# A change to a kernel

A Trainium2 kernel in raw Bass. Each change is traced through the code before it is run; then its result is given, and at the end why.

## The inputs

From the reference program:

~~~python
D_MODEL = 1024
BATCH = 1
SEQ = 256
DEPTH = 2
D_MIX = D_MODEL
RET_HEADS = 4
RET_HEAD_DIM = 128
RET_WIDTH = RET_HEADS * RET_HEAD_DIM
RET_CHUNK = 128
GDN_HEADS = 4
GDN_HEAD_DIM = 128
GDN_WIDTH = GDN_HEADS * GDN_HEAD_DIM
GDN_CHUNK = 64
CONV_K = 5
D_FF = 2816
MEM_LEN = 256
XATTN_HEADS = 4
XATTN_HEAD_DIM = D_MODEL // XATTN_HEADS
ROPE_BASE = 10000.0
NORM_EPS = 1e-6
N_SUBLAYERS = 4
IN_COLS = 4 * RET_WIDTH + 4 * GDN_WIDTH + 4 * GDN_HEADS
IN_SPLITS = (RET_WIDTH, 2 * RET_WIDTH, 3 * RET_WIDTH, 4 * RET_WIDTH,
             4 * RET_WIDTH + 3 * GDN_WIDTH, 4 * RET_WIDTH + 4 * GDN_WIDTH,
             4 * RET_WIDTH + 4 * GDN_WIDTH + 2 * GDN_HEADS)
DEPTH_2 = 1
SSM_EXPAND = 2
SSM_D_INNER = SSM_EXPAND * D_MODEL
SSM_HEAD_DIM = 64
SSM_N_HEADS = SSM_D_INNER // SSM_HEAD_DIM
SSM_N_GROUPS = 4
SSM_D_STATE = 128
SSM_CONV = 4
SSM_CHUNK = 128
SSM_CONV_DIM = SSM_D_INNER + 2 * SSM_N_GROUPS * SSM_D_STATE
ATT_HEAD_DIM = 128
ATT_HEADS_PER_GROUP = 4
def setup_inputs(seed=0):
    out = dict(first_inputs(seed))
    for name, value in second_inputs(seed + 1).items():
        if name != "x":
            out[name + "_2"] = value
    return out
def setup_inputs(seed=0):
    import zlib
    import numpy as np
    out = dict(_drawn_inputs(seed))
    spreads = {}
    factors = {'gdn_norm': 3.676,
     'norm_mix_2': 3.123,
     'b_gate_2': 22.393,
     'conv_b_2': 8.0,
     'd_skip_2': 30.528,
     'ssm_norm_2': 5.119,
     'norm_ffn_2': 3.335}
    for name, (base, spread) in spreads.items():
        noise = np.random.default_rng([zlib.crc32(name.encode()), seed]).standard_normal(out[name].shape)
        drawn = base * np.exp(spread * noise) if base else spread * noise
        out[name] = __import__('jax').numpy.asarray(drawn.astype(out[name].dtype))
    for name, factor in factors.items():
        out[name] = (out[name] * factor).astype(out[name].dtype)
    return out
~~~

## The kernel

This version passes the check below. Parts that the changes do not touch are left out, as marked.

~~~python
from contextlib import ExitStack
import numpy as np
import concourse.bass as bass
from concourse import mybir
F32 = mybir.dt.float32
F32R = mybir.dt.float32r
I32 = mybir.dt.int32
AF = mybir.ActivationFunctionType
ALU = mybir.AluOpType
AX = mybir.AxisListType.X
P = 128
SEQ = 256
NT = SEQ // P
D = 1024
# ... lines 15 to 17 left out
DEPTH = 2
HEADS = 4
EPS = 1e-6
# ... lines 21 to 23 left out
LAYER_UNITS = 102
FFN_UNITS = 3 * CH
SECOND_UNITS = 93
N_UNITS = DEPTH * LAYER_UNITS + SECOND_UNITS
SSM_HEADS, SSM_GROUPS = 32, 4
ROWS_LAYER = 9
N_ROWS = DEPTH * ROWS_LAYER + 5
TWO_PI = 2.0 * np.pi
BASE, LEVELS = 16, 3
# ... lines 33 to 38 left out
C_LEN = 1064
# ... lines 40 to 88 left out
    def count(self, name, k=1):
        self.n[name] = self.n.get(name, 0) + k
        return self.n[name]
# ... lines 92 to 95 left out
def build(nc, a, out):
    ctx = ExitStack()
    with ctx:
# ... lines 99 to 104 left out
        sems = Sems()
# ... lines 106 to 115 left out
        inverse = [nc.alloc_sbuf_tensor_at(f"inverse{i}", [P, 16, P], F32, offset=u_base + 8192 * i) for i in range(2)]
        mT_parts = sb("memT", [P, 2, KT, SEQ], F32R)
        mT = [mT_parts[:, i] for i in range(2)]
# ... lines 119 to 122 left out
        rows = sb("rows", [P, 3, D])
        cst = sb("cst", [P, C_LEN])
        lvl = sb("lvl", [P, 2 * LEVELS * P], mybir.dt.bfloat16)
        msk4 = sb("msk4", [P, 4, P], mybir.dt.bfloat16)
        small = sb("small", [P, 488])
        st = sb("st", [P, 64])
# ... lines 129 to 157 left out
        posi = view(13360, 256).bitcast(I32)
        turns, angle = view(13616, 256), view(13872, 256)
        lvl_f32 = view(14128, 2 * LEVELS * P)
        ub = view(6192, NT, D)
# ... lines 162 to 222 left out
        ysb = view(13568, NT, D)
# ... lines 224 to 234 left out
        Z_DT, Z_AL, Z_DS, Z_CW, Z_CB, Z_BG, Z_WD = 0, 32, 64, 96, 192, 216, 232
        Z_LEN = 488
        b2 = DEPTH * LAYER_UNITS
# ... lines 238 to 256 left out
        def _(sp):
            p = Prog(sp)
            sp.dma_start(x[:, 0, :], a["x"][:, 0, :]).then_inc(sems["x_in0"], 16)
            sp.dma_start(cst[:, 0:P], a["cst"][:, 0:P]).then_inc(sems["ident_in"], 16)
            for n in range(2):
                for half in range(2):
                    k = slice(half * UNIT // 2, (half + 1) * UNIT // 2)
                    sp.dma_start(raw[n][:, k], a["w"][n][:, k]).then_inc(sems[f"raw_{('first', 'landed')[half]}{n}"], 16)
# ... lines 265 to 273 stand in the diff
                sp.dma_start(raw[n % LAND][:], a["w"][n]).then_inc(sems[f"raw_landed{n % LAND}"], 16)
            for t in range(NT):
                sp.wait_ge(sems["out_ready"], t + 1)
                sp.dma_start(out[0, t * P:(t + 1) * P, :], x[:, t, :]).then_inc(sems["stored"], 16)
            sp.wait_ge(sems["stored"], 16 * NT)
        @block.gpsimd
        def _(pool):
            p = Prog(pool)
            def masks_of(l):
                for h in range(HEADS):
# ... lines 284 to 288 left out
                    m = lvl[:, (l - FIRST_LEVEL) * 2 * P:(l - FIRST_LEVEL + 1) * 2 * P].rearrange("p (a d) -> p a d", a=2)
                    pool.tensor_tensor(LM[h].rearrange("p (a b) d -> p a b d", a=2), LT[h].rearrange("p (a b) d -> p a b d", a=2),
                                       m[:, :, None, :].to_broadcast((P, 2, 2, P)), ALU.mult).then_inc(sems["level"], 1)
# ... lines 292 to 295 left out
            mix0 = [L * LAYER_UNITS + FFN_UNITS for L in range(DEPTH)]
            for n in range(N_UNITS):
# ... lines 298 to 300 left out
                for c in range(0, UNIT, UNIT // 4):
                    k = slice(c, c + UNIT // 4)
                    r = pool.tensor_tensor(wlo[n % LAND][:, k], raw[n % LAND][:, k], whi[n % RING][:, k].bitcast(F32),
# ... lines 304 to 317 stand in the diff
                if n - 19 in mix0:
                    masks_of(LAST_LEVEL)
                if n - 20 in mix0:
                    score_masks()
        @block.scalar
        def _(act):
            p = Prog(act)
            state = {"split": 0, "row": 0}
            def fn(o, i, f, **k):
                return act.activation(o, i, f, **k)
            def split(k=1):
                for _ in range(k):
                    n = state["split"]
                    if n >= N_UNITS:
# ... lines 332 to 336 left out
                    fn(whi[s][:], raw[b][:], AF.Copy).then_inc(sems["w_hi"], 1)
                    state["split"] += 1
            def split_to(u):
                split(max(0, min(u + RING, N_UNITS) - state["split"]))
            def row():
                r = state["row"]
                if r < N_ROWS:
                    if r == 0:
                        act.dma_start(rows[0:1, 0, :], a["rows"][0:1, :]).then_inc(sems["row_landed0"], 16)
                    else:
                        act.dma_start(rows[:, r % 3, :], a["rows"][r:r + 1, :].to_broadcast((P, D)))\
                            .then_inc(sems[f"row_landed{r % 3}"], 16)
# ... lines 349 to 351 left out
            def root(o, i, n, eps=None):
                act.drain()
                return fn(o, i, AF.Sqrt, scale=1.0 / n, bias=st[:, 60:61] if eps is None else eps)
            def sum_root(t, c0, n, eps, ready, done, source, parts=(0, 1)):
                for h in parts:
                    ready(h)
                    r = fn(junk[:, h * 512:(h + 1) * 512], source(h), AF.Square,
# ... lines 359 to 369 stand in the diff
                def rows_ready(h):
                    if 2 * t + h < 3:
                        act.wait_ge(sems["rows_done"], p.count("rows_done"))
                    else:
                        act.wait_ge(sems["unit_done"], last + 1)
                sum_root(t, 40, D * half * half, st[:, 60:61] if half == 1.0 else st[:, 61:62],
                         rows_ready, "rms_post", lambda h: bank[2 * t + h][:, :], parts)
            def pre_root(t):
# ... lines 378 to 380 left out
                sum_root(t, 48, D, st[:, 60:61], x_ready, "rms_pre", lambda h: x[:, t, h * 512:(h + 1) * 512])
            def first_root(t):
                act.wait_ge(sems[f"x_in{t}"], 16)
                fn(junk, x[:, t, :], AF.Square, accum_out=st[:, 48 + t:49 + t])
                root(st[:, 54 + t:55 + t], st[:, 48 + t:49 + t], D).then_inc(sems["rms_pre"], 1)
            def first_split(n, halves_of=(0, 1)):
                for half in halves_of:
# ... lines 388 to 390 left out
                    fn(whi[n][:, k], raw[n][:, k], AF.Copy).then_inc(sems[("w_hi_half", "w_hi")[half]], 1)
            def u_hi(t):
                for h in range(2):
                    b = 4 + 2 * t + h
                    act.wait_ge(sems[f"act_bank{b}"], p.count(f"act_bank{b}"))
                    fn(uT[0][:, 4 * h:4 * h + 4, t * P:(t + 1) * P], bank[b][:, :].rearrange("p (a b) -> p a b", a=4), AF.Copy)\
# ... lines 397 to 411 left out
            def hi_parts(dst, banks, n0=0):
                for n, b in enumerate(banks, n0):
                    act.wait_ge(sems[f"act_bank{b}"], p.count(f"act_bank{b}"))
                    fn(dst[0][:, 2 * n:2 * n + 2, :], bank[b][:, :].rearrange("p (a b) -> p a b", a=2), AF.Copy)\
                        .then_inc(sems["hi_part"], 1)
# ... lines 417 to 430 left out
            def chunk_by_token(u0, c):
# ... lines 432 to 446 left out
                fn(h_slot(c, 0), bank[b[0]][:, :].rearrange("p (a b) -> p a b", a=2), AF.Copy).then_inc(sems["h_hi"], 1)
# ... lines 448 to 451 left out
            def chunk_by_rows(u0, c, memory):
                act.wait_ge(sems["unit_done"], u0 + 3 * c)
                fn(gate_low, halves(4, 1), AF.Copy).then_inc(sems["gate_low"], 1)
# ... lines 455 to 461 left out
                fn(up_low, halves(6, 1), AF.Copy).then_inc(sems["up_low"], 1)
# ... lines 463 to 466 left out
                fn(h_slot(c, 0), halves(6, 0), AF.Copy).then_inc(sems["h_hi"], 1)
# ... lines 468 to 470 left out
            def rotary_tables():
# ... lines 472 to 477 left out
                fn(cosT[:, :], cosT[:, :], AF.Copy, scale=-2.0, bias=1.0).then_inc(sems["trig"], 1)
            def memory_roots():
                act.wait_ge(sems["mem_in"], p.count("mem_in", 16))
                for t in range(NT):
                    fn(junk[:, :], memx[:, t, :], AF.Square, accum_out=st[:, t:t + 1])
                    root(st[:, t:t + 1], st[:, t:t + 1], D).then_inc(sems["mem_rms"], 1)
            def memory_scaled(t, b0):
                act.wait_ge(sems["mem_recip"], p.count("mem_recip"))
                for h in range(2):
                    fn(bank[b0 + h][:, :], memx[:, t, h * 512:(h + 1) * 512], AF.Identity, scale=st[:, t:t + 1])\
                        .then_inc(sems["mem_raw"], 1)
            def memory_hi(t, b0):
                for h in range(2):
                    b = b0 + h
                    act.wait_ge(sems[f"act_bank{b}"], p.count(f"act_bank{b}"))
                    fn(mT[0][:, 4 * h:4 * h + 4, t * P:(t + 1) * P], bank[b][:, :].rearrange("p (a b) -> p a b", a=4), AF.Copy)\
                        .then_inc(sems["mem_hi"], 1)
            for L in range(DEPTH):
# ... lines 496 to 519 left out
                def tok_out(j, b):
# ... lines 521 to 525 left out
                    fn(rv[:, j, :], bank[b][:, :], AF.Copy).then_inc(sems["tok_out"], 1)
                    split_to(u + 1)
                def gate_pair(u, o):
# ... lines 529 to 532 left out
                        else:
                            act.wait_ge(sems["unit_done"], u + 2)
                        fn(osb[:, t, o:o + 512], bank[(0, 7)[t]][:, :], AF.Silu).then_inc(sems["tok_out"], 1)
# ... lines 536 to 542 stand in the diff
                tok_out(1, 1)
                for h in range(HEADS):
                    act.wait_ge(sems["ret_arg"], p.count("ret_arg"))
# ... lines 546 to 554 left out
                for j in range(6):
                    act.wait_ge(sems["unit_done"], m0 + 2 + j + 1)
                    for i in range(2):
                        c = S_CV + 5 * (2 * j + i) + 2
                        r = fn(cout[:, 2 * j + i, :], bank[2 + j][:, i * SEQ:(i + 1) * SEQ], AF.Identity,
                               scale=small[:, c:c + 1])
# ... lines 561 to 571 left out
                for j in range(4):
                    o = sq[:, 2 * j:2 * j + 2, :]
                    fn(o, o, AF.Exp, scale=-0.5).then_inc(sems["l2_scale"], 1)
                fn(st[:, 32:40], small[:, S_AL:S_AL + 8], AF.Exp)
                act.wait_ge(sems["gate_in"], p.count("gate_in"))
                fn(gat[:, :, 8:16], gat[:, :, 8:16], AF.Exp, scale=-1.0)
                fn(gat[:, :, 16:24], gat[:, :, 16:24], AF.Exp, scale=-1.0)
                act.drain()
                fn(gat[:, :, 8:16], gat[:, :, 8:16], AF.Ln, bias=1.0).then_inc(sems["softplus"], 1)
                def swap(j):
# ... lines 582 to 586 left out
                    fn(sw[j % 2][0:64], bv[64:128], AF.Copy)
                    fn(sw[j % 2][64:128], bv[0:64], AF.Copy).then_inc(sems["swapped"], 1)
# ... lines 589 to 595 left out
                fn(run[0:8, :, :], bank[4][0:8, :].rearrange("p (a b) -> p a b", a=2), AF.Copy).then_inc(sems["run_hi"], 1)
# ... lines 597 to 638 left out
                for j in range(4):
                    b = product_bank[j]
                    act.wait_ge(sems[f"act_bank{b}"], p.count(f"act_bank{b}"))
                    fn((ktok if j < 2 else vtok)[:, j % 2, :], bank[b][:, :], AF.Copy).then_inc(sems[f"act_read{b}"], 1)
                act.drain()
                for h in range(HEADS):
                    for dr in range(2):
                        r = fn(LT[h][:, dr, :], ktok[:, dr, h * P:(h + 1) * P], AF.Identity,
                               scale=gat[:, dr, 40 + 4 * dr + h:41 + 4 * dr + h])
# ... lines 648 to 708 left out
                for t in range(NT):
# ... lines 710 to 713 left out
                    fn(qtok_pair[:, :, t, :], bank[t][:, :].rearrange("p (a b) -> p a b", a=2), AF.Copy).then_inc(sems["q_tok"], 1)
# ... lines 715 to 758 left out
            fn(wdt[0], small[:, Z_WD:Z_WD + 256], AF.Copy).then_inc(sems["wdt_hi"], 1)
            def conv_in(g, j):
                u = b2 + 5 * g + j + (0 if g else 2)
                act.wait_ge(sems["unit_done"], p.value("unit_done", u + 1))
                for i in range(2):
                    ch = 6 * g + 2 * j + i
                    r = fn(cout2[g % 2][:, 2 * j + i, :], bank[conv_bank[j]][:, i * SEQ:(i + 1) * SEQ], AF.Identity,
                           scale=small[:, Z_CW + 4 * ch + 3:Z_CW + 4 * ch + 4], bias=small[:, Z_CB + ch:Z_CB + ch + 1])
# ... lines 767 to 786 left out
            fn(gs[:, :, 160:192], gs[:, :, 160:192], AF.Exp, scale=-1.0)
# ... lines 788 to 791 left out
            fn(run_ssm[0:32, :], bank[7][0:32, 0:SEQ], AF.Copy).then_inc(sems["run_hi"], 1)
# ... lines 793 to 804 left out
            for g in range(SSM_GROUPS):
# ... lines 806 to 811 left out
                    split_to(att0 + 1)
                act.wait_ge(sems["act_bank0"], p.count("act_bank0"))
                fn(Ssb, bank[0][:, :], AF.Copy).then_inc(sems["act_read0"], 1)
                for hp in range(4):
                    if hp == 2 and g == 2:
                        hi_parts(mT, (6, 1, 7))
                    if hp == 2 and g < SSM_GROUPS - 1:
                        conv_in(g + 1, 1)
                    elif hp == 2:
                        act.wait_ge(sems["unit_done"], p.value("unit_done", att0 + 2))
                        split_to(att0 + 2)
                    if hp == 2 and g == 2:
                        hi_parts(mT, (6,), 3)
                    act.wait_ge(sems["ssm_arg"], p.count("ssm_arg"))
                    fn(bank[4 + hp % 2][:, :], bank[4 + hp % 2][:, :], AF.Exp).then_inc(sems["ssm_decay"], 1)
                if g < SSM_GROUPS - 1:
                    conv_silu(g + 1, 0)
                    conv_in(g + 1, 2)
# ... lines 830 to 836 left out
            def swap(pr, j):
# ... lines 838 to 842 left out
                fn(sw2[j % 2][0:64], bv[64:128], AF.Copy)
                fn(sw2[j % 2][64:128], bv[0:64], AF.Copy).then_inc(sems["swapped"], 1)
                split_to(u + 1)
            def value_pair(pr, t):
# ... lines 847 to 850 left out
                fn(va[:, 0:2, t, :], half2(6 + t), AF.Copy).then_inc(sems["tok_out"], 1)
            def value_last(pr):
                u = att0 + 9 * pr + 8
                act.wait_ge(sems["unit_done"], p.value("unit_done", u + 1))
                fn(va[:, 2], half2(6), AF.Copy).then_inc(sems["tok_out"], 1)
                split_to(u + 1)
            def gate_out(j):
# ... lines 858 to 860 left out
                fn(sw2[0], halves(b, 1), AF.Copy).then_inc(sems["gate_low"], 1)
# ... lines 862 to 867 left out
            def exponentials(hh):
                for g in range(3):
                    act.wait_ge(sems["att_max"], p.count("att_max"))
                    for t in range(NT):
                        c = 2 * g + t
                        fn(Pb[hh][:, g, seen(t)], Pb[hh][:, g, seen(t)], AF.Exp, scale=-1.0, bias=gat[:, hh, c:c + 1],
                           accum_out=gat[:, hh, c + 6:c + 7])
            def weigh_probs():
                act.wait_ge(sems["att_norm"], p.count("att_norm"))
                for g in range(3):
                    for t in range(NT):
                        c = 36 + 2 * g + t
                        r = fn(Pb[1][:, g, seen(t)], Pb[1][:, g, seen(t)], AF.Identity, scale=gat[:, 1, c:c + 1])
                    r.then_inc(sems["act_prob"], 1)
            def probs_out():
                for g in range(3):
                    b = (6, 7, 0)[g]
                    act.wait_ge(sems[f"act_bank{b}"], p.count(f"act_bank{b}"))
                    fn(PTb[:, g], bank[b][:, 0:384], AF.Copy).then_inc(sems["probs_T"], 1)
            def head_out(pr, hh):
                act.wait_ge(sems["act_bank3"], p.count("act_bank3"))
                fn(hT[0][:, 2 * pr + hh, :], bank[3][:, 0:SEQ], AF.Copy).then_inc(sems["hi_part"], 1)
# ... lines 890 to 924 left out
            hi_parts(uT, (0, 3, 6, 7))
            for c in range(4):
# ... lines 927 to 929 left out
                fn(sw2[c % 2], halves(4 + 2 * (c % 2), 1), AF.Copy).then_inc(sems["mix_low"], 1)
                split_to(u + 2)
            for n in range(4):
# ... lines 933 to 935 left out
                fn(uT[0][:, 2 * n:2 * n + 2, :], half2(4 + n), AF.Copy).then_inc(sems["hi_part"], 1)
            split_to(b2 + 57)
            root_table()
            boundary(None, b2 + 59)
            row()
            ffn(b2 + 60)
            for t in range(NT):
                pre_root(t)
        @block.vector
        def _(dve):
            p = Prog(dve)
            state = {"row": 0}
            tt, ts, stt = dve.tensor_tensor, dve.tensor_scalar, dve.scalar_tensor_tensor
            def use_row():
                r = state["row"]
# ... lines 951 to 957 stand in the diff
                dve.drain()
                for h in range(2):
                    c = slice(h * 512, (h + 1) * 512)
                    stt(ub[:, t, c], x[:, t, c], r, w[:, c], ALU.mult, ALU.mult).then_inc(sems["u_ready"], 1)
            def first_scale(t):
                r = st[:, 54 + t:55 + t]
                dve.wait_ge(sems["rms_pre"], p.count("rms_pre"))
                dve.reciprocal(r, r)
                dve.drain()
                for h in range(2):
# ... lines 968 to 970 left out
                    stt(ub[:, t, c], bank[2 + h][:, :], r, x[:, t, c], ALU.mult, ALU.mult).then_inc(sems["u_ready"], 1)
# ... lines 972 to 988 left out
            def post_recip(t):
                r = st[:, 46 + t:47 + t]
                dve.wait_ge(sems["rms_post"], p.count("rms_post"))
                dve.reciprocal(r, r)
                dve.drain()
            def post_add(t, h):
                c = slice(h * 512, (h + 1) * 512)
                stt(x[:, t, c], bank[2 * t + h][:, :], st[:, 46 + t:47 + t], x[:, t, c], ALU.mult, ALU.add)\
                    .then_inc(sems[f"x_part{2 * t + h}"], 1)
            def row_add(t, h, last):
                c = slice(h * 512, (h + 1) * 512)
                if 2 * t + h < 3:
                    dve.wait_ge(sems["rows_done"], p.count("rows_done"))
                else:
                    dve.wait_ge(sems["unit_done"], last + 1)
                tt(x[:, t, c], bank[2 * t + h][:, :], x[:, t, c], ALU.add).then_inc(sems[f"x_part{2 * t + h}"], 1)
# ... lines 1005 to 1022 left out
            def lo_parts(dst, banks, n0=0):
                for n, b in enumerate(banks, n0):
                    dve.wait_ge(sems["hi_part"], p.count("hi_part"))
                    k = slice(2 * n, 2 * n + 2)
                    tt(dst[1][:, k, :], bank[b][:, :].rearrange("p (a b) -> p a b", a=2), dst[0][:, k, :].bitcast(F32),
                       ALU.subtract).then_inc(sems[f"dve_read{b}"], 1)
# ... lines 1029 to 1046 left out
            def chunk_by_rows(c, memory, tables):
                gate, up = halves(4, 0), halves(6, 0)
                dve.wait_ge(sems["gate_low"], p.count("gate_low"))
                tt(gate, gate, gate_low, ALU.add).then_inc(sems["gate_sum"], 1)
# ... lines 1051 to 1056 left out
                tt(up, up, up_low, ALU.add)
# ... lines 1058 to 1063 left out
            dve.memset(st[:, 60:61], EPS)
            dve.memset(st[:, 61:62], 4 * EPS)
            dve.memset(run[:, :, :].bitcast(F32), 0.0)
# ... lines 1067 to 1074 stand in the diff
                dve.drain()
                ts(raw_angle, raw_angle, cst[:, C_INV:C_INV + 1], None, ALU.mult)
                dve.drain()
                ts(raw_turns, raw_angle, float(1.0 / TWO_PI), 12582912.0, ALU.mult, ALU.add)
                dve.drain()
                ts(turns, raw_turns, 12582912.0, None, ALU.subtract)
# ... lines 1081 to 1084 left out
                for c in (c1, c2, c3):
                    stt(raw_angle, turns, -c, raw_angle, ALU.mult, ALU.add)
                    dve.drain()
                ts(angle, raw_angle, float(np.float32(3.1415925)), float(np.float32(-3.1415925)), ALU.min, ALU.max)\
                    .then_inc(sems["angle"], 1)
            mem_row = [None]
            def memory_recip():
                mem_row[0] = use_row()
                for t in range(NT):
                    dve.wait_ge(sems["mem_rms"], p.count("mem_rms"))
                    dve.reciprocal(st[:, t:t + 1], st[:, t:t + 1]).then_inc(sems["mem_recip"], 1)
            def memory_weigh(t, b0):
                for h in range(2):
                    k = slice(h * 512, (h + 1) * 512)
                    dve.wait_ge(sems["mem_raw"], p.count("mem_raw"))
                    tt(ub[:, t, k], bank[b0 + h][:, :], mem_row[0][:, k], ALU.mult).then_inc(sems["mem_u"], 1)
            def memory_lo(t, b0):
                for h in range(2):
                    o = (slice(None), slice(4 * h, 4 * h + 4), slice(t * P, (t + 1) * P))
                    dve.wait_ge(sems["mem_hi"], p.count("mem_hi"))
                    tt(mT[1][o], bank[b0 + h][:, :].rearrange("p (a b) -> p a b", a=4), mT[0][o].bitcast(F32), ALU.subtract)\
                        .then_inc(sems[f"dve_read{b0 + h}"], 1)
            for L in range(DEPTH):
# ... lines 1108 to 1122 left out
                if L == 0:
                    dve.wait_ge(sems["trig"], p.count("trig"))
                    ts(sinT[:, :], sinT[:, :], cst[:, C_INV + 1:C_INV + 2], None, ALU.mult)
# ... lines 1126 to 1149 left out
                def rotate(j):
# ... lines 1151 to 1156 left out
                    tt(dst, bv, sw[j % 2], ALU.add).then_inc(sems["rotated"], 1)
# ... lines 1158 to 1223 left out
                ts(gat[:, :, 16:24], gat[:, :, 16:24], 1.0, None, ALU.add)
                dve.drain()
                stt(gat[:, :, 0:8], gat[:, :, 0:8], -1.0, st[:, 32:40][:, None, :].to_broadcast((P, 2, 8)),
                    ALU.mult, ALU.mult).then_inc(sems["g_ready"], 1)
                dve.reciprocal(gat[:, :, 16:24], gat[:, :, 16:24])
# ... lines 1229 to 1262 left out
                lane = [cst[:, C_LANE + i:C_LANE + i + 1] for i in range(6)]
                flipped = lanes.rearrange("p f x -> p x f")
                ts(lane_sum, lanes[:, :, 0:16], lane[0], None, ALU.mult)
                for i, v in enumerate((lanes[:, :, 16:32], flipped[:, 0:16, :], flipped[:, 16:32, :])):
                    dve.drain()
                    stt(lane_sum if i < 2 else lane_lower, v, lane[1 + i], lane_sum, ALU.mult, ALU.add)
                for j in range(BASE - 1):
# ... lines 1270 to 1273 left out
                    tt(w, lane_lower[:, j + 1:BASE, j:j + 1].to_broadcast(shape), lane_inv[:, j:j + 1, 0:j + 1].to_broadcast(shape),
                       ALU.mult)
                    dve.drain()
                    tt(o, o, w, ALU.subtract)
# ... lines 1278 to 1284 stand in the diff
                    dve.transpose(inverse[0][q, :, q].rearrange("p i (q x) -> p x i q", q=2), lanes[q])
                dve.drain()
                for h in range(HEADS):
# ... lines 1288 to 1290 left out
                    dve.transpose(inverse[1][:, k, :], inverse[0][:, k, :]).then_inc(sems["t_new"], 1)
                for l in range(FIRST_LEVEL, LAST_LEVEL + 1):
                    for h in range(HEADS):
# ... lines 1294 to 1304 left out
                        elif l < LAST_LEVEL:
# ... lines 1306 to 1314 left out
                for t in range(NT):
                    z = osb[:, t, 512:1024].rearrange("p (h d) -> p h d", h=4)
                    tt(z, z, small[:, S_GN:S_GN + P][:, None, :].to_broadcast((P, 4, P)), ALU.mult)
                for h in range(HEADS):
# ... lines 1319 to 1323 left out
                    for dr in range(2):
                        r = ts(plain(h, dr)[:, dr, :], bank[b][:, dr * P:(dr + 1) * P],
                               gat[:, dr, 16 + 4 * dr + h:17 + 4 * dr + h], None, ALU.mult)
                    r.then_inc(sems[f"dve_read{b}"], 1)
                for h in range(HEADS):
# ... lines 1329 to 1331 left out
                    for dr in range(2):
                        cB = 1 - dr
                        eg = gat[:, cB, 32 + 4 * dr + h:33 + 4 * dr + h]
                        r = stt(LT[h][:, 2 + dr, :], bank[b][:, dr * P:(dr + 1) * P], eg, vtok[:, cB, hc], ALU.mult, ALU.subtract)
# ... lines 1336 to 1359 left out
                for h in range(HEADS):
# ... lines 1361 to 1363 left out
                    tt(ov, ov, DT[h][:, 0:2, :], ALU.add).then_inc(sems["gdn_out"], 1)
# ... lines 1365 to 1377 left out
                def softmax_x(h):
# ... lines 1379 to 1385 left out
                    dve.reciprocal(den, den).then_inc(sems["xden"], 1)
# ... lines 1387 to 1416 left out
            ts(gs[:, :, 0:32], gs[:, :, 0:32], 0.0, None, ALU.max).then_inc(sems["gate_in"], 1)
# ... lines 1418 to 1433 left out
            def normalise(g):
# ... lines 1435 to 1437 left out
                for c in range(2):
                    dve.wait_ge(sems["y_rms"], p.count("y_rms"))
                    dve.reciprocal(st[:, 10 + c:11 + c], st[:, 10 + c:11 + c])
                    dve.drain()
                    stt(ysb[:, c, yc], ysb[:, c, yc], st[:, 10 + c:11 + c], w[:, yc], ALU.mult, ALU.mult)\
                        .then_inc(sems["y_ready"], 1)
            for g in range(SSM_GROUPS):
                if g == 0:
                    dve.wait_ge(sems["softplus"], p.count("softplus"))
                    dve.drain()
                    tt(gs[:, :, 0:32], gs[:, :, 0:32], gs[:, :, 160:192], ALU.add)
                    dve.drain()
                    stt(gs[:, :, 32:64], gs[:, :, 0:32], -1.0, small[:, Z_AL:Z_AL + 32][:, None, :].to_broadcast((P, 2, 32)),
# ... lines 1451 to 1464 left out
                tt(cbm.rearrange("p (a b) -> p a b", a=2), bank[0][:, 0:256].rearrange("p (a b) -> p a b", a=2),
                   UI[:, None, :].to_broadcast((P, 2, P)), ALU.mult)
# ... lines 1467 to 1472 left out
                ds8 = small[:, Z_DS + 8 * g:Z_DS + 8 * g + 8][:, :, None].to_broadcast((P, 8, 64))
                def bc8(off, c):
                    return gs[:, c, off + 8 * g:off + 8 * g + 8][:, :, None].to_broadcast((P, 8, 64))
# ... lines 1476 to 1483 left out
                    tt(heads(ytmp[:, c, :]), heads(bank[b][:, :]), ds8, ALU.mult).then_inc(sems[f"dve_read{b}"], 1)
                if g:
                    normalise(g - 1)
                for hp in range(4):
                    if hp == 2 and g == 2:
                        lo_parts(mT, (6, 1, 7))
                        lo_parts(mT, (6,), 3)
                    b = 4 + hp % 2
                    E = Eb[hp % 2]
                    dve.wait_ge(sems[f"dve_bank{b}"], p.count(f"dve_bank{b}"))
                    if hp >= 2:
                        dve.wait_ge(sems["m_used"], p.count("m_used"))
                    for i in range(4):
                        c, h = i % 2, 8 * g + 2 * hp + i // 2
                        ts(bank[b][:, i * P:(i + 1) * P], bank[b][:, i * P:(i + 1) * P], gs[:, c, 64 + h:65 + h], 0.0,
# ... lines 1499 to 1502 left out
                    tt(E2, bank[b][:, :].rearrange("p (a b) -> p a b", a=2), cbm[:, None, :].to_broadcast((P, 2, 256)), ALU.mult)\
                        .then_inc(sems["m_ready"], 1)
# ... lines 1505 to 1508 left out
                tt(ytmp[:, 1, :], ytmp[:, 1, :], xdec, ALU.add)
# ... lines 1510 to 1514 left out
                for c in range(2):
                    b = (1, 7)[c]
                    dve.wait_ge(sems[f"dve_bank{b}"], p.count(f"dve_bank{b}"))
                    tt(ytmp[:, c, :], bank[b][:, :], ytmp[:, c, :], ALU.add).then_inc(sems[f"dve_read{b}"], 1)
# ... lines 1519 to 1525 left out
            def rotate(pr, j):
# ... lines 1527 to 1529 left out
                tt(rt2[j % 2], half2(b), cosT[:, None, :].to_broadcast((P, 2, SEQ)), ALU.mult)
                dve.drain()
                tt(half2(b), sw2[j % 2], sinT[:, None, :].to_broadcast((P, 2, SEQ)), ALU.mult)
                dve.drain()
                tt((qa, ka)[kind][:, g], half2(b), rt2[j % 2], ALU.add).then_inc(sems["rotated"], 1)
# ... lines 1535 to 1539 left out
            def gate_sum(j):
                dve.wait_ge(sems["gate_low"], p.count("gate_low"))
                o = halves(gate_banks[j % 2], 0)
                tt(o, o, sw2[0], ALU.add).then_inc(sems["gate_sum"], 1)
# ... lines 1544 to 1600 left out
            lo_parts(uT, (0, 3, 6, 7))
            dve.wait_ge(sems["gates_out"], p.count("gates_out", 8))
            for c in range(4):
                dve.wait_ge(sems["mix_low"], p.count("mix_low"))
                o = halves(4 + 2 * (c % 2), 0)
                tt(o, o, sw2[c % 2], ALU.add)
# ... lines 1607 to 1611 left out
            for half in range(2):
# ... lines 1613 to 1616 left out
                for n in pair:
                    dve.drain()
                    tt(half2(4 + n), half2(4 + n), mixed[:, 2 * n:2 * n + 2, :], ALU.add).then_inc(sems["mixed"], 1)
# ... lines 1620 to 1625 left out
            row_add(0, 0, last)
            row_add(0, 1, last)
            pre_scale(0, w)
            u_lo(0, 0)
            row_add(1, 0, last)
            row_add(1, 1, last)
            u_lo(0, 1)
            pre_scale(1, w)
            u_lo(1, 0)
            u_lo(1, 1)
            ffn()
            w = use_row()
            for t in range(NT):
                row_add(t, 0, N_UNITS - 1)
                row_add(t, 1, N_UNITS - 1)
            for t in range(NT):
                r = st[:, 54 + t:55 + t]
                dve.wait_ge(sems["rms_pre"], p.count("rms_pre"))
                dve.reciprocal(r, r)
                dve.drain()
                stt(x[:, t, :], x[:, t, :], r, w, ALU.mult, ALU.mult).then_inc(sems["out_ready"], 1)
        @block.tensor
        def _(pe):
            p = Prog(pe)
            state = {"unit": 0, "ffn": 0}
            last_reader = {}
            def acquire(b, reader):
# ... lines 1653 to 1793 left out
            def first_pair(banks, readers):
                a, b = banks
                if state["unit"] == 0:
                    pe.wait_ge(sems["ident_in"], 16)
                    u_transposes(0)
                    wa, wb = (whi[0], wlo[0]), (whi[1], wlo[1])
                    state["unit"] = 2
                    pe.wait_ge(sems["u_hi"], p.count("u_hi"))
                    pe.wait_ge(sems["w_hi_half"], 1)
                    part_phase(wa, 0, a, 0, 0, (0, 1))
                    pe.wait_ge(sems["w_hi"], 1)
                    part_phase(wa, 0, a, 0, 0, (2, 3))
                    pe.wait_ge(sems["first_lo"], 1)
                    part_phase(wa, 1, a, 0, 0, (0, 1))
                    lo_phase(wa, a, 0, 0, True)
                    pe.wait_ge(sems["u_hi"], p.count("u_hi"))
                    pe.wait_ge(sems["w_hi_half"], 2)
                    part_phase(wb, 0, a, 0, 1, (0, 1))
                    pe.wait_ge(sems["first_lo"], 2)
                    part_phase(wa, 1, a, 0, 0, (2, 3))
# ... lines 1814 to 1853 left out
            def memory_transposes(t, b0):
                pe.wait_ge(sems["mem_u"], p.count("mem_u", 2))
                for h in range(2):
                    last_reader[b0 + h] = f"dve_read{b0 + h}"
                    for k in range(4):
                        f = (4 * h + k) * P
                        r = pe.transpose(bank[b0 + h][:, k * P:(k + 1) * P], ub[:, t, f:f + P], ident)
                    r.then_inc(sems[f"act_bank{b0 + h}"], 1)
            def ffn(memory=False):
# ... lines 1863 to 1913 left out
                last_rows(((hT, 0), (hT, 2), (h_last, 0)), (h_ready, last_chunk, h_ready), state["unit"] < N_UNITS - 3)
# ... lines 1915 to 1917 left out
            def idle_products(n):
                for _ in range(n):
                    pe.matmul(bank[1][:, :], run[:, 0, 0:P], run[:, :, :], start=True, stop=True)
            pe.wait_ge(sems["eps_set"], 1)
            idle_products(9)
            pe.wait_ge(sems["row_landed0"], 16)
            for h in range(2):
                pe.matmul(bank[2 + h][:, :], one_row, rows[0:1, 0, h * 512:(h + 1) * 512], start=True, stop=True)\
                    .then_inc(sems["first_row"], 1)
# ... lines 1927 to 1933 stand in the diff
                pe.wait_ge(sems["ab_lo"], p.count("ab_lo"))
                acquire(0, "dve")
# ... lines 1936 to 1973 left out
                def decay_sums(h):
                    b = (3, 4)[h % 2]
                    acquire(b, "dve")
                    for dr in range(2):
                        i = 4 * dr + h
                        r = pe.matmul(bank[b][:, dr * SEQ:(dr + 1) * SEQ], sel[:, i:i + 1].to_broadcast((P, P)),
# ... lines 1980 to 2251 left out
            for g in range(SSM_GROUPS):
# ... lines 2253 to 2275 left out
                def row_sums(hp):
                    b = 4 + hp % 2
# ... lines 2278 to 2280 left out
                    for q in range(2):
                        h = 8 * g + 2 * hp + q
                        r = pe.matmul(bank[b][:, q * SEQ:(q + 1) * SEQ], sel[:, h:h + 1].to_broadcast((P, P)), run_ssm[:, :],
# ... lines 2284 to 2286 left out
                def y_part(banks, n0):
                    for t in range(NT):
                        if n0 == 0:
                            pe.wait_ge(sems["y_ready"], p.count("y_ready", (3, 1)[t]))
                        for n, b in enumerate(banks, n0):
                            if t == 0:
                                acquire(b, "dve")
                            for k in range(2):
                                f = (2 * n + k) * P
                                r = pe.transpose(bank[b][:, k * SEQ + t * P:k * SEQ + (t + 1) * P], ysb[:, t, f:f + P], ident)
                            if t == NT - 1:
                                r.then_inc(sems[f"act_bank{b}"], 1)
# ... lines 2299 to 2302 left out
                pe.wait_ge(sems["x_dt"], p.count("x_dt"))
                acquire(0, "act")
                pe.matmul(bank[0][:, :], btok, xdec, start=True, stop=True).then_inc(sems["act_bank0"], 1)
                proj_T(conv_bank[1], "conv" if g < SSM_GROUPS - 1 else "dve", uT, False,
                       (lambda: y_part((6, 1, 7), 0)) if g == 2 else None)
                if g == 2:
                    y_part((6,), 3)
                acquire(0, "dve")
                pe.matmul(bank[0][:, :], cout2[g % 2][:, 1, P:2 * P], Ssb, start=True, stop=True).then_inc(sems["dve_bank0"], 1)
                acquire(1, "dve")
                acquire(7, "dve")
                def diagonal(hp):
                    pe.wait_ge(sems["m_ready"], p.count("m_ready"))
                    for c in range(2):
                        for q in range(2):
                            h = 2 * hp + q
                            r = pe.matmul(bank[(1, 7)[c]][:, h * 64:(h + 1) * 64], Eb[hp % 2][:, 2 * q + c, :],
                                          xdt[:, c, h * 64:(h + 1) * 64], start=True, stop=True)
                        if hp == 3:
                            r.then_inc(sems[f"dve_bank{(1, 7)[c]}"], 1)
                    if hp < 3:
                        r.then_inc(sems["m_used"], 1)
                    if hp + 2 < 4:
                        row_sums(hp + 2)
# ... lines 2327 to 2426 left out
def pack(v):
# ... lines 2428 to 2481 left out
    rows = []
# ... lines 2483 to 2545 left out
~~~

## The check

Each version is built for the chip and then run in the instruction-level simulator with its race detector on. The run must end, and the outputs must be finite and agree with the reference within bounds. A version can fail by a data race, a semaphore race, a deadlock, NaN or inf, wrong values, a read of memory that it has not written, or a refusal by the build. The simulator fills memory that was never written with NaN and refuses most reads of bytes that still belong to an earlier tile.

## Change 1, to the kernel above

~~~diff
--- before.py
+++ after.py
@@ -265,9 +265,9 @@
                 if n == 0:
                     sp.dma_start(x[:, 1, :], a["x"][:, 1, :]).then_inc(sems["x_in1"], 16)
             sp.dma_start(raw[2][:], a["w"][2]).then_inc(sems["raw_landed2"], 16)
-            sp.dma_start(cst[:, P:], a["cst"][:, P:]).then_inc(sems["cst_in"], 16)
-            sp.dma_start(posi, a["pos"].to_broadcast((P, SEQ))).then_inc(sems["pos_in"], 16)
-            sp.dma_start(lvl_f32, a["lvl"]).then_inc(sems["lvl_in"], 16)
+            sp.dma_start(cst[:, P:], a["cst"][:, P:]).then_inc(sems["tables_in"], 16)
+            sp.dma_start(posi, a["pos"].to_broadcast((P, SEQ))).then_inc(sems["tables_in"], 16)
+            sp.dma_start(lvl_f32, a["lvl"]).then_inc(sems["tables_in"], 16)
             for n in range(3, N_UNITS):
                 if n >= LAND:
                     sp.wait_ge(sems["unit_done"], n - LAND + 1)
@@ -304,14 +304,14 @@
                                            ALU.subtract)
                 r.then_inc(sems["w_lo"], 1)
                 if n == 8:
-                    pool.wait_ge(sems["cst_in"], 16)
+                    pool.wait_ge(sems["tables_in"], 48)
                     for i, m in enumerate((UI, UI, LI, LI)):
                         pool.tensor_copy(msk4[:, i, :], m)
-                    pool.wait_ge(sems["lvl_in"], 16)
+                    pool.wait_ge(sems["tables_in"], 48)
                     pool.tensor_copy(lvl[:, :], lvl_f32)
                 if n - 17 in mix0:
                     pool.wait_ge(sems["unit_done"], n - 1)
-                    pool.memset(inverse[0][:, :, :], 0.0).then_inc(sems["cleared"], 1)
+                    pool.memset(inverse[0][:, :, :], 0.0).then_inc(sems["pool_side"], 1)
                     masks_of(FIRST_LEVEL)
                 if n - 18 in mix0:
                     masks_of(FIRST_LEVEL + 1)
@@ -359,11 +359,15 @@
                            accum_out=st[:, c0 + 2 * h + t:c0 + 2 * h + t + 1])
                     if done == "rms_post":
                         r.then_inc(sems["squared"], 1)
-                    act.drain()
-                    if h == 0:
+                    d = act.drain()
+                    if h == 0 and done == "rms_pre":
+                        d.then_inc(sems["pre_sum"], 1)
+                    elif h == 0:
                         fn(st[:, c0 + 4 + t:c0 + 5 + t], st[:, c0 + t:c0 + t + 1], AF.Identity, scale=1.0 / n, bias=eps)
                 if parts[-1] == 0:
                     return
+                if done == "rms_pre":
+                    act.wait_ge(sems["norm_dve"], p.count("norm_dve"))
                 fn(st[:, c0 + 6 + t:c0 + 7 + t], st[:, c0 + 2 + t:c0 + 3 + t], AF.Sqrt, scale=1.0 / n,
                    bias=st[:, c0 + 4 + t:c0 + 5 + t]).then_inc(sems[done], 1)
             def post_root(t, half, last, parts=(0, 1)):
@@ -536,7 +540,7 @@
                     split_to(u + 2)
                 act.wait_ge(sems["small_in"], p.count("small_in", 16))
                 if L == 0:
-                    act.wait_ge(sems["cst_in"], p.count("cst_in", 16))
+                    act.wait_ge(sems["tables_in"], 48)
                     fn(sel[:, :], cst[:, C_SEL:C_SEL + 32], AF.Copy)
                 fn(ab[0], small[:, S_AB:S_AB + P], AF.Copy).then_inc(sems["ab_hi"], 1)
                 tok_out(0, 0)
@@ -951,7 +955,12 @@
                 state["row"] += 1
                 dve.wait_ge(sems[f"row_landed{r % 3}"], p.count(f"row_landed{r % 3}", 16))
                 return rows[:, r % 3, :]
+            def pre_bias(t):
+                dve.wait_ge(sems["pre_sum"], p.count("pre_sum"))
+                ts(st[:, 52 + t:53 + t], st[:, 48 + t:49 + t], 1.0 / D, EPS, ALU.mult, ALU.add)\
+                    .then_inc(sems["norm_dve"], 1)
             def pre_scale(t, w):
+                pre_bias(t)
                 r = st[:, 54 + t:55 + t]
                 dve.wait_ge(sems["rms_pre"], p.count("rms_pre"))
                 dve.reciprocal(r, r)
@@ -1067,8 +1076,8 @@
             dve.memset(one_row, 1.0)
             dve.memset(st[:, 0:60], 0.0).then_inc(sems["eps_set"], 1)
             def rotary_angles():
-                dve.wait_ge(sems["cst_in"], p.count("cst_in", 16))
-                dve.wait_ge(sems["pos_in"], p.count("pos_in", 16))
+                dve.wait_ge(sems["tables_in"], 48)
+                dve.wait_ge(sems["tables_in"], 48)
                 dve.drain()
                 raw_angle, raw_turns = bank[4][:, 0:SEQ], bank[4][:, SEQ:2 * SEQ]
                 dve.tensor_copy(raw_angle, posi)
@@ -1278,7 +1287,7 @@
                 dve.drain()
                 for h in range(2):
                     ts(lanes[:, :, 16 * h:16 * h + 16], lane_inv, lane[4 + h], None, ALU.mult)
-                dve.wait_ge(sems["cleared"], p.count("cleared"))
+                dve.wait_ge(sems["pool_side"], p.count("pool_side"))
                 dve.drain()
                 for g in range(4):
                     q = slice(32 * g, 32 * g + 32)
@@ -1927,7 +1936,7 @@
             for L in range(DEPTH):
                 ffn(True)
                 if L == 0:
-                    pe.wait_ge(sems["cst_in"], 16)
+                    pe.wait_ge(sems["tables_in"], 48)
                 first_pair((0, 1), ("tok_out", "tok_out"))
                 for j in range(2):
                     proj_T(2 + j, "conv", uT)
~~~

### Trace

1. Hunks in diff order.
- SP: the loads of `cst[:, P:]`, `posi` and `lvl_f32` now all increment `tables_in` by 16, where they used `cst_in`, `pos_in` and `lvl_in`.
- Pool, `n == 8`: the two waits become `tables_in >= 48`. The memset of `inverse[0]` increments `pool_side` where it incremented `cleared`.
- ACT `sum_root`: for `rms_pre` at h = 0, the Identity that wrote `st[c0+4+t]` is gone and the drain increments `pre_sum`. A wait on `norm_dve` comes before the Sqrt.
- ACT, L == 0: the `sel` copy waits `tables_in >= 48`.
- DVE: new `pre_bias(t)` reads `st[48+t]`, writes `st[52+t]` and increments `norm_dve`. `pre_scale` calls it first.
- DVE `rotary_angles`: two waits at `tables_in >= 48`.
- DVE: the wait on `cleared` becomes a wait on `pool_side`.
- PE, L == 0: the wait becomes `tables_in >= 48`.

2. Three DMAs are in flight on one semaphore. Could a wait pass on partial completions from different DMAs? The Trainium skill's DMA page warns that a wait for an intermediate multiple of 16 can be filled by another DMA's early engine increments. Here the sum is 16 + 16 + 16 = 48, and every printed wait asks for 48. That value needs all 16 increments of each DMA, so all three buffers have landed when any of these waits passes. No printed wait uses 16 or 32 on `tables_in`.

3. Could the larger wait close a cycle? SP issues the three loads back to back after `raw[2]`, before `for n in range(3, N_UNITS)` reaches its first `unit_done` wait. None of them needs Pool, ACT, DVE or PE progress among the printed lines. The level load no longer lets `cst` consumers through early, which costs time only. Whether an omitted line still waits on `cst_in` is not visible. The printed users are all converted: Pool, ACT, DVE and PE.

4. `pool_side`: the memset on Pool increments it once per layer, when `n - 17 in mix0`. With FFN_UNITS = 3 * CH the two entries of `mix0` are 102 apart, so there is one increment for L = 0 and one for L = 1. DVE waits `p.count("pool_side")` once per layer, values 1 and 2, before the transposes into `inverse[0]`. The increment is attached to the memset itself, so it marks that instruction's completion. No other printed line touches the name, so this is a rename.

5. `pre_sum` on the drain: is it a completion signal for the accumulator of the Square? The code is `d = act.drain()` after `fn(junk..., AF.Square, accum_out=st[:, 48+t])`. The PSUM page of the Trainium skill says that a drain waits for the engine to go fully idle and may carry the increment. DVE then waits `pre_sum` and reads `st[48+t]`, which was written under that name. It writes `st[52+t]`, which is `c0+4+t` for c0 = 48, the same column the Sqrt takes as bias. The value is sum/D + EPS, equal to the removed Identity with `scale=1.0/n, bias=eps` for n = D and `st[:, 60:61]` = EPS. The operands are SBUF [P,1] fp32 with immediates, legal on DVE.

6. Does anything overlap on these columns? ACT's h = 1 Square writes `st[50+t]` while DVE works on 48+t and 52+t, so for t = 0, 1 the columns are 50, 51 against 48, 49, 52, 53. They are disjoint. The Sqrt reads `st[50+t]` after the h = 1 drain and `st[52+t]` after `norm_dve`, whose increment sits on the producing `ts`. At a later boundary, ACT's rewrite of `st[48+t]` follows its own earlier `norm_dve` wait, and DVE's rewrite of `st[52+t]` follows its earlier `rms_pre` wait. No race appears in the new handshake where both halves run.

7. Do both halves always run? The ACT half runs in every full `sum_root` with `done == "rms_pre"`, so in every `pre_root(t)`: `act.wait_ge(sems["norm_dve"], p.count("norm_dve"))`. `first_root` computes its root directly with `root(...)` and takes no such wait, and `first_scale` calls no `pre_bias`. That pair matches. `post_root` passes `"rms_post"`, keeps the Identity and takes no wait; `post_recip` is unchanged. That pair matches too.

8. The boundary before the last FFN on DVE calls `pre_scale(0, w)` and `pre_scale(1, w)`, each giving one `norm_dve`. ACT's `boundary` body is omitted. DVE places `u_lo(0, 1)` before `pre_scale(1, w)`; if ACT ran `pre_root(1)` before the `u_hi` part that `u_lo(0, 1)` needs, a cycle would form there. The order inside `boundary` is not printed, so this point stays open.

9. The end of the kernel is printed on both engines. ACT, after `ffn(b2 + 60)`:
`for t in range(NT): pre_root(t)`.
DVE, after `ffn()`: four `row_add` calls, then for each t `dve.wait_ge(sems["rms_pre"], p.count("rms_pre"))`, `dve.reciprocal(r, r)`, drain, and the `stt` that increments `out_ready`. This loop does not call `pre_scale`, and the diff adds no `pre_bias` to it.

10. Count by hand. Let K be the number of `pre_scale` calls. In the old code the waits on `rms_pre` are 2 (`first_scale`) + K + 2 (the final loop), and the increments are 2 (`first_root`) plus the `pre_root` calls. For every wait to be met by its own root, there are K + 2 `pre_root` calls, the last two being those of step 9. In the new code `norm_dve` receives K increments, from `pre_bias` only, while ACT's waits run up to K + 2.

11. Follow the last trip, t = 0. DVE finishes the `row_add` calls, so `x_part0` and `x_part1` are available. ACT runs Square h = 0, drains and increments `pre_sum`, runs Square h = 1, drains, then waits `norm_dve >= K + 1`. The semaphore stands at K. DVE waits for the `rms_pre` that only ACT's Sqrt, behind that wait, gives. ACT waits on DVE and DVE waits on ACT. SP waits `out_ready >= 1` and never stores. No other printed line increments `norm_dve`, and the last `pre_sum` increment has no reader.

12. Could an earlier surplus of `norm_dve` let the last waits pass? Each `pre_bias` is tied to one `pre_sum` by a running count, so a `pre_bias` without its `pre_root` would itself block DVE. No surplus can build up.

13. Weighing. The merged `tables_in`, the renamed `pool_side` and the arithmetic of `pre_bias` all hold on the printed lines. The final normalisation takes ACT's new wait without DVE's new increment, and that holds on every schedule. The open order of step 8 would, if bad, fail earlier in the same way. The forecast is that the run stops with ACT and DVE waiting on each other, at the final norm at the latest.

Verdict before the run: it deadlocks (chance of passing: 3 in 100).

### Result

The version deadlocked.

~~~text
DeadlockException: Deadlock detected!
simulate(): machine quiescent with 9 timeline(s) still parked — deadlock:
  Core 0: ACT is stuck at I-4888 (Activation, kernel.py:327): norm_dve (Sem155) is 18 and must be >= 19. Everything found on this core that adds to it has run; DVE I-7366 (TensorScalarPtr, kernel.py:960) is the last in program order.
  Core 0: DVE is stuck at I-7479 (Reciprocal, kernel.py:1653): rms_pre (Sem124) is 20 and must be >= 21. ACT I-4888 (Activation, kernel.py:327) would add 1, but ACT is stuck at it; 1 more instruction would add to it.
  Core 0: SP is stuck at I-669 (DMACopy, kernel.py:277): out_ready (Sem112) is 0 and must be >= 1. DVE I-7481 (TensorScalarPtr, kernel.py:1655) would add 1, but comes 2 instructions after I-7479, where DVE is stuck; 1 more instruction would add to it.
  Core 0: PE is stuck at I-19368 (EventSemaphore, just after kernel.py:1670): barrier_Pool_Activation_PE_DVE_SP_release (Sem97) is 0 and must be >= 1. PL I-19375 (EventSemaphore) would add 4, but comes 1 instruction after I-19374, where PL is stuck.
  Core 0: PL is stuck at I-19374 (EventSemaphore, just after kernel.py:303): barrier_Pool_Activation_PE_DVE_SP_gather (Sem96) is 1 and must be >= 4. ACT I-19365 (Drain, just after kernel.py:327) would add 1, but comes 7 instructions after I-4888, where ACT is stuck; 2 more instructions would add to it.
~~~

## Trying a fix

Steps 9 to 11 found this: K is 18, so ACT's final Sqrt needs `norm_dve` at 19, and DVE's Reciprocal needs `rms_pre` at 21 but finds 20. The repair must give the final DVE loop its missing `pre_bias(t)`, before the `rms_pre` wait.

~~~diff
--- before.py
+++ after.py
@@ -1649,4 +1649,5 @@
                 row_add(t, 1, N_UNITS - 1)
             for t in range(NT):
+                pre_bias(t)
                 r = st[:, 54 + t:55 + t]
                 dve.wait_ge(sems["rms_pre"], p.count("rms_pre"))
~~~

Two more `pre_bias` calls raise `norm_dve` to 20, matching ACT's 20 waits, and consume the last two `pre_sum` increments. Each call waits only for ACT's first Square and drain, which precede ACT's new wait, so no cycle remains. The write to `st[52+t]` follows the earlier Sqrt through `rms_pre`. The 18 earlier handshakes ran; the remaining risk is a value or race fault that the deadlock hid. Chance of passing: 93 in 100.

The patched version passed the check.

The run confirms the repair; it was not run on a chip. The value 18 for K comes from the deadlock message, not from steps 9 to 11, and the Sqrt that needs `norm_dve` at 19 is the first of the two closing ones. It cures the fault: each closing root now has its `pre_bias`, which also writes the bias that the Sqrt reads. It keeps the whole change but gives up an overlap: `pre_bias(0)` stands after all four `row_add` calls, so tile 0's Sqrt also waits for tile 1's additions. The merged `tables_in` passed only together with the rest.

## Why change 1 failed

The deciding rule comes from the code: a wait whose count rises by one on each trip needs one more increment for each trip. Before the change, ACT's own Identity wrote the bias `st[:, c0 + 4 + t]`, so the closing roots needed no partner call on DVE. A chip would hang too, since the semaphore never reaches the value; the Trainium skill's hang page lists an unsatisfiable semaphore wait as a cause.

The trace in hindsight. The forecast was right and reached the real cause; steps 9 to 11 decided it, and the passing run of the patched version bears them out.

Step 8 rested on the omitted `boundary` body and was rightly left open. The result settles it: 18 handshakes completed, so no earlier boundary cycle exists in this version. The run reached the closing norm, so the `tables_in` waits and both `pool_side` waits of steps 2 to 4 were met.

To carry over. When a shared helper gains a wait whose increment sits in a partner routine on another engine, list every call of the helper that takes the wait and find the increment that meets it, above all in the hand-written closing code after the last loop.
